# A change to a kernel

A Trainium2 kernel in Tile for eight cores. Each change is traced through the code before it is run; then its result is given, and at the end why.

## The inputs

From the reference program:

~~~python
D_MODEL = 1024
BATCH = 1
SEQ = 512
DEPTH = 2
N_META = 16
EXPAND = 2
D_INNER = EXPAND * D_MODEL
N_A = DEPTH // 2
N_B = DEPTH - N_A
GLA_HEADS = 4
GLA_DK_TOTAL = D_INNER // 2
GLA_HEAD_K = GLA_DK_TOTAL // GLA_HEADS
GLA_HEAD_V = D_INNER // GLA_HEADS
GLA_GATE_RANK = 16
GLA_GATE_NORMALIZER = 16.0
GLA_CHUNK = 16
GLA_IN_COLS = 2 * GLA_DK_TOTAL + D_INNER + GLA_GATE_RANK + D_INNER
FOX_HEADS = 16
FOX_HEAD_DIM = D_INNER // FOX_HEADS
FOX_BLOCK = 128
FOX_IN_COLS = 2 * D_INNER
KV_COLS = 2 * D_INNER + FOX_HEADS
RMS_EPS = 1e-6
NEG_INF = -1e30
kernel_name = "gla_fox_yoco_meta_hybrid"
_drawn_inputs = setup_float32
def setup_float32(seed: int = 0) -> dict:
    key = jax.random.key(0)
    ks = jax.random.split(key, 16)
    f32 = jnp.float32
    nrm = lambda k, shape, scale: jax.random.normal(k, shape, f32) * scale
    return {
        "x": nrm(ks[0], (BATCH, SEQ, D_MODEL), 1.0),
        "meta_tokens": nrm(ks[1], (N_META, D_MODEL), 1.0),
        "norm_g": 1.0 + nrm(ks[2], (DEPTH, D_MODEL), 0.02),
        "gla_w_in": nrm(ks[3], (N_A, D_MODEL, GLA_IN_COLS), D_MODEL ** -0.5),
        "gla_w_gate_up": nrm(ks[4], (N_A, GLA_GATE_RANK, GLA_DK_TOTAL), GLA_GATE_RANK ** -0.5),
        "gla_b_gate": nrm(ks[5], (N_A, GLA_DK_TOTAL), 0.02),
        "gla_head_norm_g": 1.0 + nrm(ks[6], (N_A, GLA_HEAD_V), 0.02),
        "gla_w_out": nrm(ks[7], (N_A, D_INNER, D_MODEL), 0.5 * D_INNER ** -0.5),
        "kv_norm_g": 1.0 + nrm(ks[8], (D_MODEL,), 0.02),
        "fox_w_kv": nrm(ks[9], (D_MODEL, KV_COLS), D_MODEL ** -0.5),
        "fox_b_forget": nrm(ks[10], (FOX_HEADS,), 0.02),
        "fox_w_in": nrm(ks[11], (N_B, D_MODEL, FOX_IN_COLS), D_MODEL ** -0.5),
        "fox_w_out": nrm(ks[12], (N_B, D_INNER, D_MODEL), 0.5 * D_INNER ** -0.5),
        "final_norm_g": 1.0 + nrm(ks[13], (D_MODEL,), 0.02),
    }
def setup_float32(seed=0):
    import zlib
    import numpy as np
    out = dict(_drawn_inputs(seed))
    spreads = {}
    factors = {'norm_g': 4.274,
     'gla_b_gate': 8.0,
     'gla_head_norm_g': 8.0,
     'kv_norm_g': 8.0,
     'fox_b_forget': 8.0,
     'final_norm_g': 2.746}
    for name, (base, spread) in spreads.items():
        noise = np.random.default_rng([zlib.crc32(name.encode()), seed]).standard_normal(out[name].shape)
        drawn = base * np.exp(spread * noise) if base else spread * noise
        out[name] = __import__('jax').numpy.asarray(drawn.astype(out[name].dtype))
    for name, factor in factors.items():
        out[name] = (out[name] * factor).astype(out[name].dtype)
    return out
def setup_inputs():
    return {k: jnp.asarray(v).astype(jnp.bfloat16) for k, v in setup_float32(0).items()}
~~~

## The kernel

This version passes the check below. Parts that the changes do not touch are left out, as marked.

~~~python
# ... lines 1 to 3 stand in the diff
import concourse.tile as tile
from concourse import mybir
ACT = mybir.ActivationFunctionType
ALU = mybir.AluOpType
BF = mybir.dt.bfloat16
F16 = mybir.dt.float16
F32 = mybir.dt.float32
U16 = mybir.dt.uint16
L = 528
HALF = 264
N = 88
M = 11
# ... lines 16 to 26 left out
QI, QD, QL32, QL64 = 0, N, 2 * N, 2 * N + 32
KD, KL64, KL32 = 2 * N + 56, 3 * N + 56, 3 * N + 120
ETOT = 3 * N + 152
# ... lines 30 to 32 left out
    cum = (j <= i).astype(np.float64)
# ... lines 34 to 43 left out
    rem = np.zeros((128, N))
# ... lines 45 to 47 left out
    off, cols, o = {}, [], 0
# ... lines 49 to 73 left out
    t[0, N + np.arange(16), np.arange(16)] = 1.0
    t[1, :, N] = 1.0
    return t.reshape(256, N + 1).astype(np.float16)
def _own_table():
    t = np.zeros((8, 128, 2 * M))
    m = np.arange(M)
    for c in range(8):
# ... lines 81 to 86 stand in the diff
    V, S, T, G = nc.vector, nc.scalar, nc.tensor, nc.gpsimd
    S.preload_act_table_set("natural_log_exp_and_others")
    o16, c16 = _consts16()
    o32, c32 = _consts32()
    d16 = nc.inline_tensor(c16, name="c16")
    d32 = nc.inline_tensor(c32, name="c32")
# ... lines 93 to 99 stand in the diff
        PS = ctx.enter_context(tc.psum_pool(name="ps", bufs=1))
        def bank(shape, dt=F32):
            return PS.tile(shape, dt, tag="mm", name="mm", bufs=8)
        cid = nc.sync.partition_id()
        head = cid // 2
        half = cid % 2
        xin = ins["x"]
        def q_sync(dst, src):
            nc.sync.dma_start(out=dst, in_=src)
        def wload(dst, src):
            nc.sync.dma_start(out=dst, in_=src.rearrange("(k p) c -> p k c", p=128))
        xt = [P.tile([N + 16, 1024], BF, name="x0"), P.tile([N, 1024], BF, name="x1"), P.tile([N, 1024], BF, name="x2")]
        S.dma_start(out=xt[0][N:N + 16, :], in_=ins["meta_tokens"][:, :])
        q_sync(xt[0][16:N, :], xin[0, bass.ds(half * 264, 72), :])
        q_sync(xt[0][0:16, :], xin[0, bass.ds(half * 248, 16), :])
        gw = ins["gla_w_in"]
        wk = P.tile([128, 8, 256], BF, name="wk", tag="wk")
        wq = P.tile([128, 8, 256], BF, name="wq", tag="wq")
        wv = P.tile([128, 8, 512], BF, name="wv", tag="wv")
        wr = P.tile([128, 8, 512], BF, name="wr", tag="wr")
        wg = P.tile([128, 8, 16], BF, name="wg")
        rows1 = P.tile([16, 128], BF, name="rows1")
        rows = P.tile([20, 128], BF, name="rows")
        kbf = P.tile([128, 128 + N], BF, name="kbf")
        hsel = P.tile([128, N + 1], F16, name="hsel")
        k16 = P.tile([128, c16.shape[1]], F16, name="k16")
        wup = P.tile([17, 256], BF, name="wup")
        k32 = P.tile([128, c32.shape[1]], F32, name="k32")
        S.dma_start(out=rows1[:], in_=ins["norm_g"][:, :].flatten().rearrange("(k p) -> k p", p=128))
# ... lines 129 to 139 stand in the diff
        G.dma_start(out=rows[0:8, :], in_=ins["kv_norm_g"][:].rearrange("(k p) -> k p", p=128))
        G.dma_start(out=rows[8:16, :], in_=ins["final_norm_g"][:].rearrange("(k p) -> k p", p=128))
        G.dma_start(out=rows[16:20, :], in_=ins["gla_head_norm_g"][:, :].flatten().rearrange("(k p) -> k p", p=128))
        wload(wq[:], gw[0, :, bass.ds(head * 256, 256)])
        q_sync(k32[:], d32[:, :])
        wload(wr[:, 0:4], gw[0, 0:512, bass.ds(head * 512 + 4112, 512)])
        wload(wr[:, 4:8], gw[0, 512:1024, bass.ds(head * 512 + 4112, 512)])
        wo1 = P.tile([128, 4, 1024], BF, name="wo1")
        nc.sync.dma_start(out=wo1[:], in_=ins["gla_w_out"][0, :, :].rearrange("(k p) c -> p k c", p=128))
        xo = [P.tile([N + M, 1024], BF, name="xo0"), P.tile([2 * M, 1024], BF, name="xo1"), P.tile([2 * M, 1024], BF, name="xo2")]
        q_sync(xo[0][0:16, :], ins["meta_tokens"][:, :])
        q_sync(xo[0][16:N, :], xin[0, 0:72, :])
        q_sync(xo[0][N:N + M, :], xin[0, bass.ds(cid * M + 248, M), :])
# ... lines 153 to 158 left out
        w2k = P.tile([128, 8, 256], BF, name="w2k")
        w2v = P.tile([128, 8, 258], BF, name="w2v")
        w2q = P.tile([128, 8, 256], BF, name="w2q")
        w2r = P.tile([128, 8, 256], BF, name="w2r")
# ... lines 163 to 167 left out
        with nc.allow_non_contiguous_dma(reason="two forget columns"):
            wload(w2v[:, :, 256:258], kvw[:, bass.ds(cid * 2 + 4096, 2)])
        bf_row = P.tile([1, 2], BF, name="bf_row")
        q_sync(bf_row[:], ins["fox_b_forget"][:].rearrange("(o c) -> o c", o=1))
        wo2 = P.tile([128, 2, 1024], BF, name="wo2", tag="wk")
        nc.sync.dma_start(out=wo2[:], in_=ins["fox_w_out"][0, :, :].rearrange("(k p) c -> p k c", p=128))
        def c16v(name, n=None, m=None):
            o, w = o16[name]
            return k16[0:(n or 128), o:o + (m or w)]
        def c32v(name):
            o, w = o32[name]
            return k32[0:N, o:o + w]
        id16 = c16v("id")
        idb = kbf[:, 0:128]
# ... lines 182 to 205 stand in the diff
        ktl = []
        gtl = []
        for b in range(3):
            t = P.tile([128, 2, 5, N], BF, name="ktd%d" % b)
            G.memset(t[:], 0.0)
            ktl.append(t)
            t = P.tile([17, N], F16, name="gtx%d" % b)
            V.memset(t[:], 1.0)
            gtl.append(t)
        KT = P.tile([128, 2, L], F16, name="KT")
        QT = P.tile([128, 2, L], F16, name="QT")
        SR = P.tile([128, 2, L], F16, name="SR")
        XH = P.tile([128, 8, L], F16, name="XH", tag="wv")
        V2 = [P.tile([N, 256], F16, name="V2_%d" % t) for t in range(6)]
        FL = [P.tile([N, 2], F32, name="FL%d" % t) for t in range(6)]
        CB = P.tile([128, 2, L], F32, name="CB", tag="wq")
        h1 = [P.tile([128, 8, 2 * M], F32, name="h1_%d" % j) for j in range(3)]
        rs1 = P.tile([128, 8, 128], F16, name="rs1")
        rs2 = P.tile([128, 8, 128], F16, name="rs2")
        ra = [P.tile([N, 1024], F16, name="ra%d" % j) for j in range(3)]
        rb = [P.tile([128, 8, 8, 2, M], F16, name="rb%d" % j) for j in range(3)]
        rc = [P.tile([N, 1024], F16, name="rc%d" % t) for t in range(6)]
        rd = [P.tile([128, 8, 8, M], BF, name="rd%d" % t) for t in range(6)]
        shared = [t[:] for t in [rs1, rs2] + ra + rb + rc + rd]
        cc = ctx.enter_context(
            tc.collective(replica_groups=[list(range(8))], shared_outs=shared, sems=20))
        def send(dst, src, sem, **kw):
            n = cc.remote_dma_broadcast_einops(dst, src, remote_sem=cc.sems[sem], **kw)
            cc.wait_inc(cc.sems[sem], n, acquire=[dst])
# ... lines 235 to 392 stand in the diff
                if s == 1:
                    terms.append((kt[:, :, 4, :], ql32[:]))
                if s == 2:
                    terms.append((kt[:, :, 3, :], ql64[:]))
                cnt = 0
                for lt, rt in terms:
# ... lines 399 to 419 stand in the diff
                T.matmul(op[:, c, :], d["vs"][:, c * 128:(c + 1) * 128], d["at"][:], start=True, stop=False)
                if b:
                    for i in range(2):
# ... lines 423 to 645 stand in the diff
~~~

## The check

Each version is built for the chip and then run in the instruction-level simulator with its race detector on. The run must end, and the outputs must be finite and agree with the reference within bounds. A version can fail by a data race, a semaphore race, a deadlock, NaN or inf, wrong values, a read of memory that it has not written, or a refusal by the build. The simulator fills memory that was never written with NaN and refuses most reads of bytes that still belong to an earlier tile. Tile gives a tile its slot at its first write; tiles of one tag take their slots in the order in which the code first writes them, while other ready work may be reordered; a deadlock over slots is found when the kernel is built.

## Change 1, to the kernel above

~~~diff
--- before.py
+++ after.py
@@ -1,3 +1,4 @@
+from contextlib import ExitStack
 import numpy as np
 import ml_dtypes
 import concourse.bass as bass
@@ -81,6 +82,60 @@
         t[c, c * M + m, m] = 1.0
         t[c, N + m, M + m] = 1.0
     return t.reshape(1024, 2 * M).astype(ml_dtypes.bfloat16)
+class Plan:
+    HOP = 0.2
+    def __init__(self, arrivals, resources):
+        self.free = {}
+        self.time = dict(arrivals)
+        self.res = {k: [0.0] * n for k, n in resources.items()}
+        self.chains = []
+    def add(self, gen, prio):
+        self.chains.append([prio, gen, 0.0, None, next(gen)])
+    def start(self, chain):
+        eng, dur, deps, acq, rel, sig = chain[4]
+        t = chain[2] + (self.HOP if chain[3] not in (None, eng) else 0.03)
+        t = max(t, self.free.get(eng, 0.0))
+        for d in deps:
+            if d not in self.time:
+                return None
+            t = max(t, self.time[d] + self.HOP)
+        need = {}
+        for a in acq:
+            need[a] = need.get(a, 0) + 1
+        for a, n in need.items():
+            if len(self.res[a]) < n:
+                return None
+            t = max(t, sorted(self.res[a])[n - 1] + self.HOP)
+        return t
+    def run(self):
+        while self.chains:
+            cand = [(self.start(c), i) for i, c in enumerate(self.chains)]
+            cand = [(t, i) for t, i in cand if t is not None]
+            assert cand, [c[4] for c in self.chains]
+            first = min(cand)[0]
+            t, i = min(((t, i) for t, i in cand if t <= first + 0.25), key=lambda x: (self.chains[x[1]][0], x[0]))
+            c = self.chains[i]
+            eng, dur, deps, acq, rel, sig = c[4]
+            end = t + dur
+            self.free[eng] = end
+            for a in acq:
+                self.res[a].sort()
+                self.res[a].pop(0)
+            for a in rel:
+                a, _, lag = a.partition("@")
+                self.res[a].append(end + float(lag or 0))
+            for a in sig:
+                a, _, lag = a.partition("@")
+                self.time[a] = end + float(lag or 0)
+            c[2], c[3] = end, eng
+            try:
+                c[4] = next(c[1])
+            except StopIteration:
+                self.chains.pop(i)
+def step(eng, dur, deps="", acq="", rel="", sig=""):
+    return eng, dur, deps.split(), acq.split(), rel.split(), sig.split()
+def pe(cols):
+    return cols / 2000.0
 def kernel(tc, ins, outs):
     nc = tc.nc
     out = outs[0]
@@ -93,7 +148,6 @@
     dbf = nc.inline_tensor(_constsbf(), name="cbf")
     dhalf = nc.inline_tensor(_half_table(), name="chalf")
     down = nc.inline_tensor(_own_table(), name="cown")
-    from contextlib import ExitStack
     with ExitStack() as ctx:
         P = ctx.enter_context(tc.sbuf_pool(name="persist", bufs=1))
         W = ctx.enter_context(tc.sbuf_pool(name="work", bufs=2))
@@ -129,11 +183,11 @@
         G.dma_start(out=kbf[:], in_=dbf[:, :])
         q_sync(hsel[:], dhalf[bass.ds(half * 128, 128), :])
         G.dma_start(out=wg[:], in_=gw[0, :, 4096:4112].rearrange("(k p) c -> p k c", p=128))
-        wload(wk[:], gw[0, :, bass.ds(head * 256 + 1024, 256)])
         G.dma_start(out=wup[0:16, :], in_=ins["gla_w_gate_up"][0, :, :])
         G.dma_start(out=wup[16:17, :], in_=ins["gla_b_gate"][:, :])
         q_sync(xt[1][:], xin[0, bass.ds(half * 264 + 72, N), :])
         q_sync(k16[:], d16[:, :])
+        wload(wk[:], gw[0, :, bass.ds(head * 256 + 1024, 256)])
         wload(wv[:, 0:4], gw[0, 0:512, bass.ds(head * 512 + 2048, 512)])
         wload(wv[:, 4:8], gw[0, 512:1024, bass.ds(head * 512 + 2048, 512)])
         q_sync(xt[2][:], xin[0, bass.ds(half * 264 + 160, N), :])
@@ -182,24 +236,19 @@
         negm = kbf[:, 128:128 + N]
         ones_bf = P.tile([128, 128], BF, name="ones_bf")
         V.memset(ones_bf[:], 1.0)
+        warm = P.tile([128, 512], BF, name="warm")
+        V.memset(warm[:], 1.0)
         ones_row = P.tile([1, 128], BF, name="ones_row")
         V.memset(ones_row[:], 1.0)
         epsc = P.tile([128, 1], F32, name="epsc")
         V.memset(epsc[:], EPS)
-        warm = P.tile([128, 512], BF, name="warm")
-        G.memset(warm[:], 1.0)
         wps = bank([128, 512])
-        for i in range(12):
+        for i in range(8):
             T.matmul(wps[:], ones_bf[:], warm[:], start=True, stop=True)
         gains = P.tile([128, 36], F32, name="gains")
         gps = bank([128, 16], BF)
         T.transpose(gps[:], rows1[:], idb[0:16, 0:16])
         V.tensor_copy(gains[:, 0:16], gps[:])
-        def more_gains():
-            gps2 = bank([128, 20], BF)
-            T.transpose(gps2[:], rows[:], idb[0:20, 0:20])
-            V.tensor_copy(gains[:, 16:36], gps2[:])
-            V.tensor_scalar_mul(ghead[:], gains[:, 32:36], 1.0 / 64.0)
         ghead = P.tile([128, 4], F32, name="ghead")
         sflag = P.tile([128, 1], F32, name="sflag")
         V.tensor_copy(sflag[:], hsel[:, N:N + 1])
@@ -235,158 +284,217 @@
         def rstd_from(dst, src, n, inv):
             S.activation(dst, src, ACT.Ln, bias=epsc[0:n, :], scale=inv)
             S.activation(dst, dst, ACT.Exp, bias=0.0, scale=-0.5)
-        def silu(dst, rp, shape, eng):
+        def silu(dst, rp, shape, eng, width, sig):
+            yield step("DVE", 0.07 + width * 1.04e-3, acq="sil", rel="ps")
             rcl = W.tile([128] + shape, F16, name="sil_r")
             V.tensor_scalar_max(rcl[:], rp, -80.0)
+            w = 0.1 + width * 0.83e-3
+            yield step("ACT", w)
             e = W.tile([128] + shape, F32, name="sil_e")
             S.activation(e[:], rcl[:], ACT.Exp, scale=-1.0)
+            yield step("ACT", w)
             S.activation(e[:], e[:], ACT.Ln, bias=1.0)
+            yield step("ACT", w)
             sg = W.tile([128] + shape, F16, name="sil_s")
             S.activation(sg[:], e[:], ACT.Exp, scale=-1.0)
+            if eng is V:
+                yield step("DVE", 0.07 + width * 0.55e-3, rel="sil", sig=sig)
+            else:
+                yield step("POOL", 0.1 + width * 2e-3, rel="sil", sig=sig)
             eng.tensor_mul(dst, rcl[:], sg[:])
-        def logsig(dst, src, shape, tag):
-            ab = W.tile(shape, F32, name=tag)
-            S.activation(ab[:], src, ACT.Abs)
-            S.activation(ab[:], ab[:], ACT.Exp, scale=-1.0)
-            S.activation(ab[:], ab[:], ACT.Ln, bias=1.0)
-            V.scalar_tensor_tensor(dst, src, 0.0, ab[:], op0=ALU.min, op1=ALU.subtract)
         B = [dict() for _ in range(3)]
+        def more_gains():
+            yield step("PE", 0.03, "rows", acq="ps")
+            gps2 = bank([128, 20], BF)
+            T.transpose(gps2[:], rows[:], idb[0:20, 0:20])
+            yield step("DVE", 0.18, rel="ps", sig="gains")
+            V.tensor_copy(gains[:, 16:36], gps2[:])
+            V.tensor_scalar_mul(ghead[:], gains[:, 32:36], 1.0 / 64.0)
         def prep(b):
             d = B[b]
             rows_n = N + 16 if b == 0 else N
+            if b == 0:
+                yield step("ACT", 1.04, "x0")
+            else:
+                yield step("DVE", 1.14, "x%d" % b)
             junk = W.tile([N + 16, 1024], BF, name="junk", tag="z")
-            rs = W.tile([N + 16, 1], F32, name="rs")
+            rs = P.tile([N + 16, 1], F32, name="rs%d" % b)
             if b == 0:
                 S.activation(junk[0:rows_n, :], xt[b][:], ACT.Square, accum_out=rs[0:rows_n, :])
             else:
                 V.tensor_tensor_reduce(out=junk[0:rows_n, :], in0=xt[b][:], in1=xt[b][:], op0=ALU.mult, op1=ALU.add, scale=1.0, scalar=0.0, accum_out=rs[0:rows_n, :])
+            yield step("ACT", 0.45)
             rstd_from(rs[0:rows_n, :], rs[0:rows_n, :], rows_n, 1.0 / 1024.0)
-            dg = W.tile([N + 16, N], F16, name="dg")
+            yield step("DVE", 0.15, "hsel k16")
+            dg = P.tile([N + 16, N], F16, name="dg%d" % b)
             pick = hsel[0:rows_n, 0:N] if b == 0 else id16[0:N, 0:N]
             V.tensor_scalar_mul(dg[0:rows_n, :], pick, rs[0:rows_n, :])
             xn = P.tile([128, 8, N], F16, name="xn%d" % b)
+            d["xn"] = xn
+            yield step("PE", pe(704), acq="ps ps")
+            tps = []
             for a in range(2):
                 tp = bank([128, 4, N])
+                tps.append(tp)
                 for k in range(4):
                     c = a * 4 + k
                     T.matmul(tp[:, k, :], xt[b][:, c * 128:(c + 1) * 128], dg[0:rows_n, :], start=True, stop=True)
-                V.tensor_mul(xn[:, a * 4:a * 4 + 4, :], tp[:], gains[:, a * 4:a * 4 + 4].unsqueeze(2).broadcast_to([128, 4, N]))
-            d["xn"] = xn
+            for a in range(2):
+                yield step("DVE", 0.43, rel="ps", sig="xn%d" % b if a else "")
+                V.tensor_mul(xn[:, a * 4:a * 4 + 4, :], tps[a][:], gains[:, a * 4:a * 4 + 4].unsqueeze(2).broadcast_to([128, 4, N]))
+        def gate(b):
+            d = B[b]
+            yield step("PE", pe(704), "xn%d wg" % b, acq="ps")
+            xn = d["xn"]
             gp = bank([16, N])
             for k in range(8):
                 T.matmul(gp[:], wg[:, k, :], xn[:, k, :], start=k == 0, stop=k == 7)
+            yield step("ACT", 0.13, rel="ps")
             gt = gtl[b]
             S.copy(gt[0:16, :], gp[:])
+            yield step("PE", pe(256), "wup", acq="ps")
             lg = bank([N, 256])
             T.matmul(lg[:], gt[:], wup[:], start=True, stop=True)
+            yield step("ACT", 0.27)
+            ab = P.tile([N, 256], F32, name="ab%d" % b)
+            S.activation(ab[:], lg[:], ACT.Abs)
+            yield step("ACT", 0.33)
+            S.activation(ab[:], ab[:], ACT.Exp, scale=-1.0)
+            yield step("ACT", 0.33)
+            S.activation(ab[:], ab[:], ACT.Ln, bias=1.0)
+            yield step("DVE", 0.34, rel="ps", sig="la%d" % b)
             la = P.tile([N, 256], F16, name="la%d" % b)
-            logsig(la[:], lg[:], [N, 256], "ab")
+            V.scalar_tensor_tensor(la[:], lg[:], 0.0, ab[:], op0=ALU.min, op1=ALU.subtract)
             d["la"] = la
         def kk(b):
             d = B[b]
-            xn = d["xn"]
+            yield step("PE", pe(16 * N), "xn%d wk" % b, acq="ps")
             kp = bank([128, 2, N])
             for c in range(2):
                 for k in range(8):
-                    T.matmul(kp[:, c, :], wk[:, k, c * 128:(c + 1) * 128], xn[:, k, :], start=k == 0, stop=k == 7)
+                    T.matmul(kp[:, c, :], wk[:, k, c * 128:(c + 1) * 128], d["xn"][:, k, :], start=k == 0, stop=k == 7)
+            yield step("ACT", 0.2, rel="ps", sig="ks%d" % b)
             ks = P.tile([128, 2, N], F16, name="ks%d" % b)
             S.copy(ks[:], kp[:])
             d["ks"] = ks
         def vv(b):
             d = B[b]
-            xn = d["xn"]
+            yield step("PE", pe(2048), "xn%d wv0" % b, acq="ps")
             vp = bank([N, 512])
-            for k in range(8):
-                T.matmul(vp[:], xn[:, k, :], wv[:, k, :], start=k == 0, stop=k == 7)
+            for k in range(4):
+                T.matmul(vp[:], d["xn"][:, k, :], wv[:, k, :], start=k == 0, stop=False)
+            yield step("PE", pe(2048), "wv1")
+            for k in range(4, 8):
+                T.matmul(vp[:], d["xn"][:, k, :], wv[:, k, :], start=False, stop=k == 7)
+            yield step("ACT", 0.48, rel="ps", sig="vs%d" % b)
             vs = P.tile([N, 512], F16, name="vs%d" % b)
             S.activation(vs[:], vp[:], ACT.Copy, scale=1.0 / 16.0)
             d["vs"] = vs
         def rem(b):
             d = B[b]
+            yield step("PE", pe(256 + 128 + 50), "la%d ks%d k16" % (b, b), acq="ps ps ps")
             la, ks = d["la"], d["ks"]
             er = bank([N, 256])
             T.matmul(er[:], c16v("trem", N), la[:], start=True, stop=True)
-            ers = W.tile([N, 256], F32, name="ers")
-            S.activation(ers[:], er[:], ACT.Exp)
             ktp = bank([N, 256], F16)
             for i in range(2):
                 T.transpose(ktp[:, i * 128:(i + 1) * 128], ks[:, i, :], id16)
-            kr = P.tile([N, 256], F16, name="kr%d" % b)
-            V.tensor_mul(kr[:], ktp[:], ers[:])
-            d["kr"] = kr
             dps = bank([128, 2])
             oe = o16["te"][0] + QI + N - 1
             for i in range(2):
                 T.matmul(dps[:, i:i + 1], la[:, i * 128:(i + 1) * 128], k16[0:N, oe:oe + 1], start=True, stop=True)
+            yield step("ACT", 0.27, acq="ers", rel="ps")
+            ers = W.tile([N, 256], F32, name="ers")
+            S.activation(ers[:], er[:], ACT.Exp)
+            yield step("DVE", 0.34, rel="ps ers", sig="kr%d" % b)
+            kr = P.tile([N, 256], F16, name="kr%d" % b)
+            V.tensor_mul(kr[:], ktp[:], ers[:])
+            d["kr"] = kr
+            yield step("ACT", 0.05, rel="ps", sig="dec%d" % b)
             dec = P.tile([128, 2], F32, name="dec%d" % b)
             S.activation(dec[:], dps[:], ACT.Exp)
             d["dec"] = dec
         def state(b):
             d = B[b]
-            st = P.tile([128, 2, 512], F16, name="st%d" % b)
+            yield step("PE", pe(1024), "kr%d vs%d" % (b, b), acq="ps ps")
+            sps = []
             for i in range(2):
                 sp = bank([128, 512])
                 T.matmul(sp[:], d["kr"][:, i * 128:(i + 1) * 128], d["vs"][:], start=True, stop=True)
+                sps.append(sp)
+            st = P.tile([128, 2, 512], F16, name="st%d" % b)
+            d["st"] = st
+            for i in range(2):
+                sig = "st%d" % b if i else ""
                 if b:
-                    V.scalar_tensor_tensor(st[:, i, :], B[b - 1]["st"][:, i, :], d["dec"][:, i:i + 1], sp[:], op0=ALU.mult, op1=ALU.add)
+                    yield step("DVE", 0.66, "st%d dec%d" % (b - 1, b), rel="ps", sig=sig)
+                    V.scalar_tensor_tensor(st[:, i, :], B[b - 1]["st"][:, i, :], d["dec"][:, i:i + 1], sps[i][:], op0=ALU.mult, op1=ALU.add)
                 elif i:
-                    S.copy(st[:, i, :], sp[:])
+                    yield step("ACT", 0.48, rel="ps", sig=sig)
+                    S.copy(st[:, i, :], sps[i][:])
                 else:
-                    V.tensor_copy(st[:, i, :], sp[:])
-            d["st"] = st
+                    yield step("DVE", 0.6, rel="ps", sig=sig)
+                    V.tensor_copy(st[:, i, :], sps[i][:])
         def handoff():
+            yield step("POOL", 0.1, "st2", sig="rs1@1.6")
             send(rs1[:], B[2]["st"][:].rearrange("p i (r f) -> p (i r) f", f=128), 0, rearrange="R p S f -> S p R f")
+            yield step("POOL", 1.1, "rs1")
             s2 = P.tile([128, 4, 2, 128], F16, name="s2")
             ev = rs1[:].rearrange("p (h s) f -> p h s f", s=2)[:, :, 0, :]
             G.tensor_copy(s2[:, :, 0, :], ev)
             G.tensor_copy(s2[:, :, 1, :], ev)
+            yield step("POOL", 0.1, sig="rs2@1.6")
             send(rs2[:], s2[:].rearrange("p h s f -> p (h s) f"), 1, rearrange="R p S f -> S p R f")
-            for b in range(1, 3):
-                sc = P.tile([128, 2], F32, name="sc%d" % b)
-                prev = B[b - 1].get("sc")
-                if prev is None:
-                    V.tensor_scalar_mul(sc[:], B[0]["dec"][:], sflag[:])
-                else:
-                    V.tensor_mul(sc[:], prev[:], B[b - 1]["dec"][:])
-                B[b]["sc"] = sc
+        def carry(b):
+            yield step("DVE", 0.13, "dec%d" % (b - 1) + (" sc1" if b == 2 else ""), sig="sc%d" % b)
+            sc = P.tile([128, 2], F32, name="sc%d" % b)
+            if b == 1:
+                V.tensor_scalar_mul(sc[:], B[0]["dec"][:], sflag[:])
+            else:
+                V.tensor_mul(sc[:], B[1]["sc"][:], B[1]["dec"][:])
+            B[b]["sc"] = sc
         def qq(b):
             d = B[b]
-            xn, la, ks = d["xn"], d["la"], d["ks"]
+            yield step("PE", pe(16 * N), "xn%d wq" % b, acq="ps")
             qp = bank([128, 2, N])
             for c in range(2):
                 for k in range(8):
-                    T.matmul(qp[:, c, :], wq[:, k, c * 128:(c + 1) * 128], xn[:, k, :], start=k == 0, stop=k == 7)
-            q = W.tile([128, 2, N], F16, name="qs")
+                    T.matmul(qp[:, c, :], wq[:, k, c * 128:(c + 1) * 128], d["xn"][:, k, :], start=k == 0, stop=k == 7)
+            yield step("ACT", 0.2, rel="ps", sig="q%d" % b)
+            q = P.tile([128, 2, N], F16, name="qs%d" % b)
             S.copy(q[:], qp[:])
+            d["q"] = q
+        def ee(b):
+            d = B[b]
+            yield step("PE", pe(2 * ETOT), "la%d k16" % b, acq="ps ps es")
             es = W.tile([128, 2, ETOT], F32, name="es")
+            d["es"] = es
             oe = o16["te"][0]
+            eps_ = []
             for i in range(2):
-                ee = bank([128, ETOT])
-                T.matmul(ee[:], la[:, i * 128:(i + 1) * 128], k16[0:N, oe:oe + ETOT], start=True, stop=True)
-                S.activation(es[:, i, :], ee[:], ACT.Exp)
-            qi = P.tile([128, 2, N], F16, name="qi%d" % b)
-            qx = P.tile([128, 2, N], F16, name="qx%d" % b)
-            qd = W.tile([128, 2, N], BF, name="qd")
-            ql32 = W.tile([128, 2, 32], BF, name="ql32")
-            ql64 = W.tile([128, 2, 24], BF, name="ql64")
-            kt = ktl[b]
+                et = bank([128, ETOT])
+                T.matmul(et[:], d["la"][:, i * 128:(i + 1) * 128], k16[0:N, oe:oe + ETOT], start=True, stop=True)
+                eps_.append(et)
+            for i in range(2):
+                yield step("ACT", 0.42, rel="ps", sig="es%d" % b if i else "")
+                S.activation(es[:, i, :], eps_[i][:], ACT.Exp)
+        def aa(b):
+            d = B[b]
+            ends = [(0, 32), (32, 64), (64, N)]
+            yield step("DVE", 0.75, "q%d es%d ks%d" % (b, b, b))
+            q, ks, es, kt = d["q"], d["ks"], d["es"], ktl[b]
+            qd = P.tile([128, 2, N], BF, name="qd%d" % b)
+            ql32 = P.tile([128, 2, 32], BF, name="ql32_%d" % b)
+            ql64 = P.tile([128, 2, 24], BF, name="ql64_%d" % b)
             V.tensor_mul(qd[:], q[:], es[:, :, QD:QD + N])
+            for s, (a, e) in enumerate(ends):
+                V.tensor_mul(kt[:, :, s, a:e], ks[:, :, a:e], es[:, :, KD + a:KD + e])
+            yield step("DVE", 0.6)
             V.tensor_mul(ql64[:], q[:, :, 64:N], es[:, :, QL64:QL64 + 24])
             V.tensor_mul(ql32[:], q[:, :, 32:64], es[:, :, QL32:QL32 + 32])
-            ends = [(0, 32), (32, 64), (64, N)]
-            for s, (a, e) in enumerate(ends):
-                V.tensor_mul(kt[:, :, s, a:e], ks[:, :, a:e], es[:, :, KD + a:KD + e])
             V.tensor_mul(kt[:, :, 3, 0:64], ks[:, :, 0:64], es[:, :, KL64:KL64 + 64])
             V.tensor_mul(kt[:, :, 4, 0:32], ks[:, :, 0:32], es[:, :, KL32:KL32 + 32])
-            V.tensor_mul(qi[:], q[:], es[:, :, QI:QI + N])
-            d["qi"], d["qx"] = qi, qx
-            for i in range(2):
-                V.tensor_scalar_mul(qx[:, i, :], qi[:, i, :], d["sc"][:, i:i + 1] if b else sflag[:])
-            d["qd"], d["ql32"], d["ql64"] = qd, ql32, ql64
-        def aa(b):
-            d = B[b]
-            kt, qd, ql32, ql64 = ktl[b], d["qd"], d["ql32"], d["ql64"]
-            ends = [(0, 32), (32, 64), (64, N)]
+            yield step("PE", 0.28, acq="ps")
             ap = bank([N, N])
             for s, (a, e) in enumerate(ends):
                 terms = [(kt[:, :, s, :], qd[:, :, a:e])]
@@ -399,21 +507,32 @@
                     for i in range(2):
                         cnt += 1
                         T.matmul(ap[:, a:e], lt[:, i, :], rt[:, i, :], start=cnt == 1, stop=cnt == 2 * len(terms))
+            yield step("DVE", 0.16, "k32", rel="ps", sig="at%d" % b)
             at = P.tile([N, N], F16, name="at%d" % b)
             V.tensor_mul(at[:], ap[:], c32v("tril"))
             d["at"] = at
+            yield step("DVE", 0.55, "sc%d" % b if b else "", rel="es", sig="qi%d" % b)
+            qi = P.tile([128, 2, N], F16, name="qi%d" % b)
+            qx = P.tile([128, 2, N], F16, name="qx%d" % b)
+            V.tensor_mul(qi[:], q[:], es[:, :, QI:QI + N])
+            for i in range(2):
+                V.tensor_scalar_mul(qx[:, i, :], qi[:, i, :], d["sc"][:, i:i + 1] if b else sflag[:])
+            d["qi"], d["qx"] = qi, qx
         def rr(b):
             d = B[b]
-            xn = d["xn"]
+            yield step("PE", pe(16 * N), "xn%d wr0 wr1" % b, acq="ps")
             rp = bank([128, 4, N])
             for c in range(4):
+                if c == 2:
+                    yield step("PE", pe(16 * N))
                 for k in range(8):
-                    T.matmul(rp[:, c, :], wr[:, k, c * 128:(c + 1) * 128], xn[:, k, :], start=k == 0, stop=k == 7)
+                    T.matmul(rp[:, c, :], wr[:, k, c * 128:(c + 1) * 128], d["xn"][:, k, :], start=k == 0, stop=k == 7)
             sr = P.tile([128, 4, N], F16, name="sr%d" % b)
-            silu(sr[:], rp[:], [4, N], V)
             d["sr"] = sr
+            yield from silu(sr[:], rp[:], [4, N], V, 4 * N, "sr%d" % b)
         def oy(b):
             d = B[b]
+            yield step("PE", pe(4 * N * (3 if b else 1)), "vs%d at%d qi%d" % (b, b, b) + (" st%d" % (b - 1) if b else "") + " rs2", acq="ps")
             s0 = rs2[:].rearrange("p (i r) f -> p i r f", i=2)
             op = bank([128, 4, N])
             for c in range(4):
@@ -423,223 +542,255 @@
                         T.matmul(op[:, c, :], B[b - 1]["st"][:, i, c * 128:(c + 1) * 128], d["qi"][:, i, :], start=False, stop=False)
                 for i in range(2):
                     T.matmul(op[:, c, :], s0[:, i, c, :], d["qx"][:, i, :], start=False, stop=i == 1)
+            yield step("ACT", 0.36)
             sq = W.tile([128, 4, N], BF, name="sq")
             S.activation(sq[:], op[:], ACT.Square)
+            yield step("DVE", 0.88, "sr%d gains" % b, rel="ps")
             u = W.tile([128, 4, N], F16, name="u")
             for c in range(4):
                 V.scalar_tensor_tensor(u[:, c, :], op[:, c, :], ghead[:, c:c + 1], d["sr"][:, c, :], op0=ALU.mult, op1=ALU.mult)
+            yield step("PE", 0.1, acq="ps")
             ssp = bank([N, 1])
             for c in range(4):
                 T.matmul(ssp[:], sq[:, c, :], ones_bf[:, 0:1], start=c == 0, stop=c == 3)
+            yield step("PE", pe(2048), "wo1", acq="ps")
+            ys = []
+            def ymm(hf):
+                y = bank([N, 512])
+                for c in range(4):
+                    T.matmul(y[:], u[:, c, :], wo1[:, c, hf * 512:(hf + 1) * 512], start=c == 0, stop=c == 3)
+                ys.append(y)
+            ymm(0)
+            yield step("ACT", 0.3, rel="ps")
             rs = W.tile([N, 1], F32, name="ors")
             rstd_from(rs[:], ssp[:], N, 1.0 / 512.0)
+            yield step("DVE", 0.07)
             V.tensor_scalar_mul(rs[:], rs[:], 64.0)
+            yield step("PE", pe(2048), acq="ps ya")
+            ymm(1)
             ya = W.tile([N, 1024], F16, name="ya", tag="ya")
-            for hf in range(2):
-                hs = slice(hf * 512, (hf + 1) * 512)
-                y = bank([N, 512])
-                for c in range(4):
-                    T.matmul(y[:], u[:, c, :], wo1[:, c, hs], start=c == 0, stop=c == 3)
-                if hf == 0:
-                    S.activation(ya[:, hs], y[:], ACT.Copy, scale=rs[:])
-                else:
-                    V.tensor_scalar_mul(ya[:, hs], y[:], rs[:])
+            yield step("ACT", 0.57, rel="ps")
+            S.activation(ya[:, 0:512], ys[0][:], ACT.Copy, scale=rs[:])
+            yield step("DVE", 0.66, rel="ps")
+            V.tensor_scalar_mul(ya[:, 512:1024], ys[1][:], rs[:])
+            yield step("POOL", 0.1, rel="ya@1.5", sig="ra%d@1.5" % b)
             send(ra[b][:], ya[:], 2 + b, rearrange="R (S t) f -> S (R t) f", sizes={"t": M})
-        def bcast_rstd(h, m):
-            sq = W.tile([128, 8, 2 * M], BF, name="hsq")
+        def rms_steps(h, m, out):
+            yield step("ACT", 0.2, rel="")
+            sq = W.tile([128, 8, 2 * M], BF, name="hsq", bufs=4)
             S.activation(sq[:, :, 0:m], h, ACT.Square)
+            yield step("PE", 0.2, acq="ps")
             sp = bank([128, m])
             for k in range(8):
                 T.matmul(sp[:], ones_bf[:], sq[:, k, 0:m], start=k == 0, stop=k == 7)
-            r = W.tile([128, 2 * M], F32, name="hr")
-            rstd_from(r[:, 0:m], sp[:], 128, 1.0 / 1024.0)
-            return r
+            yield step("ACT", 0.35, rel="ps")
+            rstd_from(out, sp[:], 128, 1.0 / 1024.0)
         def owner1(j):
             m = 2 * M
+            yield step("PE", 0.42, "ra%d xo" % j, acq="ps")
             hp = bank([128, 8, m])
             xsel = osel[0:N + M, :] if j == 0 else idb[0:m, 0:m]
             for k in range(8):
                 ks = slice(k * 128, (k + 1) * 128)
                 T.matmul(hp[:, k, :], xo[j][:, ks], xsel, start=True, stop=False)
                 T.matmul(hp[:, k, :], ra[j][:, ks], c16v("sel1", N), start=False, stop=True)
+            yield step("DVE", 0.25)
             V.tensor_copy(h1[j][:], hp[:])
-            r = bcast_rstd(hp[:], m)
-            xb = W.tile([128, 8, m], F16, name="xb")
+            r = P.tile([128, m], F32, name="hr%d" % j)
+            yield from rms_steps(hp[:], m, r[:])
+            yield step("DVE", 0.25, rel="ps")
+            xb = P.tile([128, 8, m], F16, name="xb%d" % j)
             V.tensor_mul(xb[:], h1[j][:], r[:].unsqueeze(1).broadcast_to([128, 8, m]))
+            yield step("POOL", 0.1, sig="rb%d@2.0" % j)
             send(rb[j][:].rearrange("p r k h t -> p r k (h t)"), xb[:], 5 + j, repeat="R p k t -> S p R k t")
         w2s = {}
-        def fold_gains():
-            for nm, w, g0 in (("k", w2k, 16), ("q", w2q, 8), ("r", w2r, 8), ("v", w2v, 16)):
-                t = w[:].bitcast(F16)
-                for k in range(8):
-                    V.tensor_scalar_mul(t[:, k, :], w[:, k, :], gains[:, g0 + k:g0 + k + 1])
-                w2s[nm] = t
+        def fold(nm, w, g0):
+            t = w[:].bitcast(F16)
+            w2s[nm] = t
+            for k in range(8):
+                yield step("DVE", 0.2, "gains w2" + nm, sig="f" + nm if k == 7 else "")
+                V.tensor_scalar_mul(t[:, k, :], w[:, k, :], gains[:, g0 + k:g0 + k + 1])
         def both(t, j):
             return t.rearrange("p c (h n) -> p c h n", h=2)[:, :, :, j * N:(j + 1) * N]
-        def proj(j):
+        def relay(j):
             dst = both(XH[:], j).rearrange("p k h (r t) -> p k h r t", t=M)
             for h in range(2):
+                yield step("DVE", 0.25, "rb%d" % j, sig="xh%d" % j if h else "")
                 V.tensor_copy(dst[:, :, h], rb[j][:, :, :, h, :].rearrange("p r k t -> p k r t"))
+        def proj(nm, j):
             x = both(XH[:], j)
-            ps = {}
-            for nm in ("k", "q", "r"):
-                pp = bank([128, 2, 2, N])
-                for c in range(2):
-                    for k in range(8):
-                        T.matmul(pp[:, c], w2s[nm][:, k, c * 128:(c + 1) * 128], x[:, k], start=k == 0, stop=k == 7)
-                if nm == "k":
-                    V.tensor_copy(both(KT[:], j), pp[:])
-                elif nm == "q":
-                    S.activation(both(QT[:], j), pp[:], ACT.Copy, scale=128.0 ** -0.5)
-                else:
-                    silu(both(SR[:], j), pp[:], [2, 2, N], G)
-            for h in range(2):
-                t = 3 * h + j
-                vf = bank([N, 258])
+            yield step("PE", pe(16 * 2 * N / 2), "xh%d f%s" % (j, nm), acq="ps")
+            pp = bank([128, 2, 2, N])
+            for c in range(2):
+                if c:
+                    yield step("PE", pe(16 * 2 * N / 2))
                 for k in range(8):
-                    T.matmul(vf[:], XH[:, k, t * N:(t + 1) * N], w2s["v"][:, k, :], start=k == 0, stop=False)
-                T.matmul(vf[:, 256:258], ones_row[:, 0:N], bf_row[:], start=False, stop=True)
-                logsig(FL[t][:], vf[:, 256:258], [N, 2], "fa")
-                S.copy(V2[t][:], vf[:, 0:256])
-        PP = {}
-        def scores(t):
+                    T.matmul(pp[:, c], w2s[nm][:, k, c * 128:(c + 1) * 128], x[:, k], start=k == 0, stop=k == 7)
+            if nm == "k":
+                yield step("DVE", 0.43, rel="ps", sig="K%d" % j)
+                V.tensor_copy(both(KT[:], j), pp[:])
+            elif nm == "q":
+                yield step("ACT", 0.36, rel="ps", sig="Q%d" % j)
+                S.activation(both(QT[:], j), pp[:], ACT.Copy, scale=128.0 ** -0.5)
+            else:
+                yield from silu(both(SR[:], j), pp[:], [2, 2, N], G, 4 * N, "SR%d" % j)
+        def vproj(t):
+            yield step("PE", pe(2100), "xh%d fv" % (t % 3), acq="ps")
+            vf = bank([N, 258])
+            for k in range(8):
+                T.matmul(vf[:], XH[:, k, t * N:(t + 1) * N], w2s["v"][:, k, :], start=k == 0, stop=False)
+            T.matmul(vf[:, 256:258], ones_row[:, 0:N], bf_row[:], start=False, stop=True)
+            yield step("ACT", 0.06)
+            ab = P.tile([N, 2], F32, name="fa%d" % t)
+            S.activation(ab[:], vf[:, 256:258], ACT.Abs)
+            yield step("ACT", 0.28, sig="V%d" % t)
+            S.copy(V2[t][:], vf[:, 0:256])
+            yield step("ACT", 0.25)
+            S.activation(ab[:], ab[:], ACT.Exp, scale=-1.0)
+            S.activation(ab[:], ab[:], ACT.Ln, bias=1.0)
+            yield step("DVE", 0.07, rel="ps", sig="FL%d" % t)
+            V.scalar_tensor_tensor(FL[t][:], vf[:, 256:258], 0.0, ab[:], op0=ALU.min, op1=ALU.subtract)
+        def cum(t):
             t0 = t * N
             mk = t0 + N
+            yield step("PE", 0.4, "FL%d k32" % t + (" CB%d" % (t - 1) if t else ""), acq="ps")
             cp = bank([128, 2, N])
             for h in range(2):
                 T.matmul(cp[:, h, :], FL[t][:, h:h + 1].broadcast_to([N, 128]), c32v("tf"), start=True, stop=True)
+            yield step("ACT", 0.45, rel="ps", sig="CB%d" % t)
             for h in range(2):
                 if t:
                     S.activation(CB[:, h, t0:mk], cp[:, h, :], ACT.Identity, bias=CB[:, h, t0 - 1:t0])
                 else:
                     S.copy(CB[:, h, t0:mk], cp[:, h, :])
-            ps = []
-            segs = [(0, min(mk, 5 * N))] + ([(5 * N, mk)] if mk > 5 * N else [])
-            for h in range(2):
-                z = W.tile([N, L], F32, name="z", tag="z")
-                mx = W.tile([N, 2], F32, name="mx")
-                for i, (a, e) in enumerate(segs):
-                    sp = bank([N, e - a])
-                    has = e == mk
-                    T.matmul(sp[:], QT[:, h, t0:mk], KT[:, h, a:e], start=True, stop=not has)
-                    if has:
-                        T.matmul(sp[:, t0 - a:e - a], idb[0:N, 0:N], negm[0:N, :], start=False, stop=True)
-                    V.tensor_tensor_reduce(out=z[:, a:e], in0=sp[:], in1=CB[0:N, h, a:e], op0=ALU.add, op1=ALU.max, scale=1.0, scalar=-3e38, accum_out=mx[:, i:i + 1])
-                if len(segs) == 2:
-                    V.tensor_max(mx[:, 0:1], mx[:, 0:1], mx[:, 1:2])
-                V.tensor_scalar_mul(mx[:, 0:1], mx[:, 0:1], -1.0)
-                p = W.tile([N, L], F16, name="p", bufs=4)
-                sm = W.tile([N, 1], F32, name="sm", bufs=4)
-                S.activation(p[:, 0:mk], z[:, 0:mk], ACT.Exp, bias=mx[:, 0:1], accum_out=sm[:])
-                V.reciprocal(sm[:], sm[:])
-                V.tensor_scalar_mul(p[:, 0:mk], p[:, 0:mk], sm[:])
-                ps.append(p)
-            PP[t] = ps
-        def pv(t):
+        PP = {}
+        U = {}
+        def scores(t, h):
             t0 = t * N
             mk = t0 + N
-            ps = PP[t]
-            op = bank([128, 2, N])
-            for h in range(2):
-                pt = bank([N, 6, N], F16)
-                for j in range(t + 1):
-                    T.transpose(pt[:, j, :], ps[h][:, j * N:(j + 1) * N], id16[0:N, 0:N])
-                pts = W.tile([N, 6, N], F16, name="pts")
-                V.tensor_copy(pts[:, 0:t + 1, :], pt[:, 0:t + 1, :])
-                for j in range(t + 1):
-                    T.matmul(op[:, h, :], V2[j][:, h * 128:(h + 1) * 128], pts[:, j, :], start=j == 0, stop=j == t)
-            u = W.tile([128, 2, N], F16, name="u2")
-            V.tensor_mul(u[:], op[:], SR[:, :, t0:mk])
+            segs = [(0, min(mk, 5 * N))] + ([(5 * N, mk)] if mk > 5 * N else [])
+            need = " ".join("K%d" % j for j in range(min(t, 2) + 1)) + " Q%d" % (t % 3)
+            yield step("PE", pe(mk + N), need, acq=" ".join(["ps"] * len(segs)))
+            sps = []
+            for a, e in segs:
+                sp = bank([N, e - a])
+                has = e == mk
+                T.matmul(sp[:], QT[:, h, t0:mk], KT[:, h, a:e], start=True, stop=not has)
+                if has:
+                    T.matmul(sp[:, t0 - a:e - a], idb[0:N, 0:N], negm[0:N, :], start=False, stop=True)
+                sps.append(sp)
+            yield step("DVE", 0.2 + mk * 1.04e-3, "CB%d" % t, acq="z", rel=" ".join(["ps"] * len(segs)))
+            z = W.tile([N, L], F32, name="z", tag="z")
+            mx = W.tile([N, 2], F32, name="mx", bufs=4)
+            for i, (a, e) in enumerate(segs):
+                V.tensor_tensor_reduce(out=z[:, a:e], in0=sps[i][:], in1=CB[0:N, h, a:e], op0=ALU.add, op1=ALU.max, scale=1.0, scalar=-3e38, accum_out=mx[:, i:i + 1])
+            if len(segs) == 2:
+                V.tensor_max(mx[:, 0:1], mx[:, 0:1], mx[:, 1:2])
+            V.tensor_scalar_mul(mx[:, 0:1], mx[:, 0:1], -1.0)
+            yield step("ACT", 0.3 + mk * 0.83e-3, acq="p", rel="z")
+            p = W.tile([N, L], F16, name="p", bufs=4)
+            sm = W.tile([N, 1], F32, name="sm", bufs=4)
+            S.activation(p[:, 0:mk], z[:, 0:mk], ACT.Exp, bias=mx[:, 0:1], accum_out=sm[:])
+            yield step("DVE", 0.2 + mk * 0.27e-3, sig="p%d%d" % (t, h))
+            V.reciprocal(sm[:], sm[:])
+            V.tensor_scalar_mul(p[:, 0:mk], p[:, 0:mk], sm[:])
+            PP[t, h] = p
+        def pv(t, h):
+            t0 = t * N
+            mk = t0 + N
+            yield step("PE", pe(mk), "p%d%d " % (t, h) + " ".join("V%d" % i for i in range(t + 1)), acq="ps", rel="p@0.2")
+            p = PP[t, h]
+            pt = bank([N, 6, N], F16)
+            for j in range(t + 1):
+                T.transpose(pt[:, j, :], p[:, j * N:(j + 1) * N], id16[0:N, 0:N])
+            yield step("DVE", 0.07 + mk * 0.53e-3, acq="pts", rel="ps")
+            pts = W.tile([N, 6, N], F16, name="pts")
+            V.tensor_copy(pts[:, 0:t + 1, :], pt[:, 0:t + 1, :])
+            yield step("PE", pe(mk), acq="ps", rel="pts")
+            op = bank([128, N])
+            for j in range(t + 1):
+                T.matmul(op[:], V2[j][:, h * 128:(h + 1) * 128], pts[:, j, :], start=j == 0, stop=j == t)
+            yield step("DVE", 0.16, "SR%d" % (t % 3), acq="u2", rel="ps", sig="u%d%d" % (t, h))
+            u = W.tile([128, N], F16, name="u2", bufs=4)
+            V.tensor_mul(u[:], op[:], SR[:, h, t0:mk])
+            U[t, h] = u
+        def y2(t):
+            yield step("PE", pe(1024), "u%d0 u%d1 wo2" % (t, t), acq="ps ya")
             yb = W.tile([N, 1024], F16, name="yb", tag="ya")
             for hf in range(2):
                 hs = slice(hf * 512, (hf + 1) * 512)
+                if hf:
+                    yield step("PE", pe(1024), acq="ps", rel="u2 u2")
                 y = bank([N, 512])
                 for i in range(2):
-                    T.matmul(y[:], u[:, i, :], wo2[:, i, hs], start=i == 0, stop=i == 1)
-                (S.copy if hf == 0 else V.tensor_copy)(yb[:, hs], y[:])
+                    T.matmul(y[:], U[t, i][:], wo2[:, i, hs], start=i == 0, stop=i == 1)
+                if hf == 0:
+                    y0 = y
+            yield step("ACT", 0.48, rel="ps")
+            S.copy(yb[:, 0:512], y0[:])
+            yield step("DVE", 0.6, rel="ps")
+            V.tensor_copy(yb[:, 512:1024], y[:])
+            yield step("POOL", 0.1, rel="ya@1.5", sig="rc%d@1.5" % t)
             send(rc[t][:], yb[:], 8 + t, rearrange="R (S t) f -> S (R t) f", sizes={"t": M})
         def owner2(t):
             j, h = t % 3, t // 3
+            yield step("PE", 0.2, "rc%d" % t, acq="ps")
             hp = bank([128, 8, M])
             for k in range(8):
                 T.matmul(hp[:, k, :], rc[t][:, k * 128:(k + 1) * 128], c16v("sel2", N), start=True, stop=True)
-            h2 = W.tile([128, 8, M], F32, name="h2")
+            yield step("DVE", 0.16, rel="ps")
+            h2 = P.tile([128, 8, M], F32, name="h2_%d" % t)
             V.tensor_add(h2[:], hp[:], h1[j][:, :, h * M:(h + 1) * M])
-            r = bcast_rstd(h2[:], M)
+            r = P.tile([128, M], F32, name="hr2_%d" % t)
+            yield from rms_steps(h2[:], M, r[:])
+            yield step("DVE", 0.35)
             V.tensor_mul(h2[:], h2[:], gains[:, 24:32].unsqueeze(2).broadcast_to([128, 8, M]))
-            xf = W.tile([128, 8, M], BF, name="xf")
-            V.tensor_mul(xf[:], h2[:], r[:, 0:M].unsqueeze(1).broadcast_to([128, 8, M]))
+            xf = P.tile([128, 8, M], BF, name="xf%d" % t)
+            V.tensor_mul(xf[:], h2[:], r[:].unsqueeze(1).broadcast_to([128, 8, M]))
+            yield step("POOL", 0.1, sig="rd%d@1.5" % t)
             send(rd[t][:], xf[:], 14 + t, repeat="R p k t -> S p R k t")
         def final(t):
+            yield step("DVE", 0.25, "rd%d" % t, acq="fin")
             xl = W.tile([128, 8, N], BF, name="xl")
             V.tensor_copy(xl[:].rearrange("p k (r t) -> p k r t", r=8), rd[t][:].rearrange("p r k t -> p k r t"))
+            yield step("PE", pe(1024), acq="ps")
             tp = bank([N, 1024], BF)
             for k in range(8):
                 T.transpose(tp[:, k * 128:(k + 1) * 128], xl[:, k, :], idb)
+            yield step("ACT", 0.48)
             ob = W.tile([N, 1024], BF, name="ob")
             S.copy(ob[:, 0:512], tp[:, 0:512])
+            yield step("DVE", 0.33, rel="ps")
             V.tensor_copy(ob[:, 512:1024], tp[:, 512:1024])
+            yield step("SP", 0.6, rel="fin@2.5")
             if t == 0:
                 nc.sync.dma_start(out=out[0, 0:72, :], in_=ob[16:N, :])
             else:
                 nc.sync.dma_start(out=out[0, t * N - 16:t * N + N - 16, :], in_=ob[:])
-        prep(0)
-        kk(0)
-        prep(1)
-        kk(1)
-        vv(0)
-        prep(2)
-        rem(0)
-        kk(2)
-        more_gains()
-        rem(1)
-        state(0)
-        vv(1)
-        rem(2)
-        state(1)
-        vv(2)
-        state(2)
-        handoff()
-        qq(0)
-        rr(0)
-        aa(0)
-        qq(1)
-        rr(1)
-        aa(1)
-        oy(0)
-        qq(2)
-        rr(2)
-        aa(2)
-        oy(1)
-        owner1(0)
-        oy(2)
-        owner1(1)
-        fold_gains()
-        proj(0)
-        owner1(2)
-        scores(0)
-        proj(1)
-        pv(0)
-        scores(1)
-        proj(2)
-        owner2(0)
-        pv(1)
-        scores(2)
-        scores(3)
-        pv(2)
-        owner2(1)
-        final(0)
-        scores(4)
-        pv(3)
-        owner2(2)
-        final(1)
-        scores(5)
-        pv(4)
-        owner2(3)
-        final(2)
-        pv(5)
-        owner2(4)
-        final(3)
-        owner2(5)
-        final(4)
-        final(5)
+        plan = Plan(
+            dict(x0=2.9, hsel=3.2, wg=4.0, x1=4.5, k16=5.1, wk=6.7, wup=6.0, wv0=8.3, wv1=9.9, x2=10.4, rows=10.4,
+                 wq=12.0, k32=12.3, wr0=13.9, wr1=15.5, wo1=18.7, xo=20.6, w2k=22.6, w2q=24.2, w2r=25.8, w2v=27.8,
+                 wo2=29.4),
+            dict(ps=8, es=2, ers=2, sil=2, ya=2, z=2, p=4, pts=2, u2=4, fin=2))
+        chains = []
+        for b in range(3):
+            chains += [prep(b), gate(b), kk(b), vv(b), rem(b), state(b)]
+        chains.append(handoff())
+        chains.append(more_gains())
+        chains += [carry(1), carry(2)]
+        for b in range(3):
+            chains += [oy(b), owner1(b), qq(b), ee(b), aa(b), rr(b)]
+        chains += [relay(j) for j in range(3)]
+        for nm, w, g0 in (("k", w2k, 16), ("q", w2q, 8), ("v", w2v, 16), ("r", w2r, 8)):
+            chains.append(fold(nm, w, g0))
+        for j in range(3):
+            chains += [proj("k", j), proj("q", j)]
+        for t in range(6):
+            chains += [cum(t), final(t), owner2(t), scores(t, 0), scores(t, 1), pv(t, 0), pv(t, 1), y2(t)]
+            chains += [vproj(t)]
+            if t < 3:
+                chains += [proj("r", t)]
+        for i, c in enumerate(chains):
+            plan.add(c, i)
+        with tc.manual_schedule():
+            plan.run()
~~~

### Trace

1. Hunks in order.
 - Import: `ExitStack` moves to the top.
 - `Plan`, `step`, `pe`: host-side Python that picks an emission order from estimated times and counted resources.
 - DMA order: the `wk` load moves behind `k16`.
 - Setup: `warm` is memset on V, and eight warm-up matmuls replace twelve.
 - Phases: each becomes a generator with `yield step(...)`. Many W tiles become P tiles per block (`rs`, `dg`, `ab`, `fa`, `qs`, `qd`, `ql32`, `ql64`, `hr`, `xb`, `h2`, `xf`). `u2` becomes [128, N] with 4 bufs, `mx` and `hsq` get 4 bufs, and the pv output becomes one bank per head.
 - Tail: the chain list is run in `tc.manual_schedule()`.

2. Does the plan mark a signal before its producer is emitted? `run` sets `self.time[a]` and then calls `next(c[1])` in the same pass, so the code behind a `yield` is emitted before another chain is considered. `rem` has `yield step("DVE", 0.34, rel="ps ers", sig="kr%d" % b)` and then `kr` and `d["kr"]`. `state` waits for "kr%d vs%d". Every reader therefore follows its writer in the trace.

3. Dictionary entries. `d["sc"]` comes from `carry(b)`, and `aa` waits "sc1" or "sc2"; b=0 uses `sflag`. `d["es"]` is set in `ee`, and `aa` waits "es%d". `d["xn"]` is set before "xn%d". `PP[t, h]` is set in the step signed "p%d%d", and `U[t, h]` in "u%d%d". `w2s[nm]` is set before the first yield of `fold`, which `add` executes. `ghead` is created before any generator runs, and "gains" is emitted before `u` in `oy`. All are bound.

4. Dependency names. x0 to x2, wv0, wv1, wr0, wr1, wo1, xo, w2k, w2q, w2r, w2v, wo2, rows, hsel, k16 and k32 are all in the arrivals. rs2, ra, rb, rc, rd, xh, K, Q, V, FL, CB, SR and u are signalled by chains. "rs1@1.6" is split at "@" before storing, so `rs1` is the key. No chain waits on a missing name.

5. PSUM count. prep acquires 2 and releases 1+1; gate 1+1 against 1+1; rem 3 against 1+1+1; state 2 against 1+1. oy acquires op, ssp, y0, y1 and releases after `u`, after rstd and after the two evacuations. scores(5) has mk=528 and segments (0,440) and (440,528): 2 acquired, 2 released. y2 matches as well. Eight banks suffice for the counted order.

6. Accumulation across a yield: `vv` opens a group for k 0 to 3 and yields before k 4 to 7. The Trainium skill's PSUM page says a starting matmul clears written bits over its own bank and quadrants. Other work emitted between uses other `bank` tiles, each a whole bank, so the partial sum in `vp` survives. `rr` yields between c=1 and c=2, where both earlier groups are complete. Values hold.

7. Bank sharing by two engines: in `owner1`, `V.tensor_copy(h1[j][:], hp[:])` and the ACT Square both read `hp`. In `vproj`, ACT and DVE read `vf`. Tile's dependencies serialize same-bank accesses of two engines, and the schedule fixes order without removing these waits.

8. Can the planner itself run dry? Scores take banks with K and Q while waiting for CB, which needs vproj and cum. scores(0,*) hold 2, and t=1 needs K1. `vproj(0)` stands before `scores(1,*)` in the list and needs only xh0 and fv. cum(0) comes first of its group. Holding all eight with scores would need K2; xh0 arrives with owner 0, well before xh2 by the relay order. No dry state is found, though the full timetable cannot be run by hand.

9. Slots the plan does not count: `sq`, `u` and `ors` in W with 2 bufs, three oy chains. Suppose all three become ready with rs2 at time 0. PE: op0 to 0.18, op1 to 0.70, op2 to 1.23. ACT: sq0 to 0.74, sq1 near 1.3, sq2 from 1.4. DVE: u0 from 0.94 to 1.82. ssp0, behind u0, comes near 2.0. So sq2 is emitted on ACT before the last reader of sq0, ssp0, is emitted on PE. Does this close a cycle?

10. ssp0 reads only `sq0` and `ones_bf` and takes a free bank. PE work ahead of it is op1 and op2, and neither needs anything behind sq2 on ACT. ACT waits, PE proceeds, and sq0's slot is freed. Whether a release traced later may serve an earlier first write is answered by printed code: the `wo2` DMA, tag "wk", bufs=1, stands before every `kk` matmul that reads `wk`, in the passing version and in this one. Step 9 is a stall, not by itself a deadlock.

11. `u` likewise: the third write, from about 2.7 on DVE, needs the end of ymm(1) of oy(0). PE: ymm(0) of oy(0) 2.0 to 3.1, ssp1 and ymm(0) of oy(1) to about 4.3. DVE's rs scale of oy(0) falls near 3.9. At 4.3 ymm(1) of oy(0) and ssp2 compete, and the lower index, oy(0), is taken. ymm(1) reads u0, already written, so it does not wait on u2. If ssp2 and ymm(0) of oy(2) came ahead of it, a cycle would exist; priorities prevent that in this estimate. A late sr2 only delays u2.

12. Other pools. junk shares tag z, but each has one instruction. sil, es, ers, z, p, pts, ya, fin and u2 are counted with limits equal to their bufs. `hsq` has 4 against short lives.

13. Operands: `rs` and `dg` cover 104 partitions, legal for 128. `xf` and `r[:]` have width M on both sides. `pt` is 6·88·2 = 1056 bytes, inside a bank. GpSimd touches only SBUF: its silu multiply reads `rcl` and `sg`. The new P tiles add several KiB per partition while the W copies go; the total cannot be formed from the printed lines.

14. Collectives: Pool sends follow one emission order built from constants, with no `cid` in it, so all cores issue them alike; no core waits for a send another has queued behind a different wait.

15. Weighing: no certain fault. The riskiest place is the uncounted `sq` and `u` slots in `oy`; `ssp0`'s sole data source `sq[:, c, :]` and oy(0)'s lower chain index close it. The forecast is a pass, with a slot deadlock as the main alternative.

Verdict before the run: it passes the check (chance of passing: 60 in 100).

### Result

The version deadlocked.

~~~text
concourse.bass_interp.DeadlockException: Deadlock detected!
Tile rs1_257 (needed by I-258, InstCustomDveAnt from kernel.py::325) is waiting for a slot of tag 'rs1' (without tag= or offset=, a tile's tag is its name) of pool 'persist' (bufs=1); all of that tag's slots are held by rs1_226.
Tile wo2_168 (needed by I-169, InstDMACopy from kernel.py::227) is waiting for a slot of tag 'wk' of pool 'persist' (bufs=1); all of that tag's slots are held by wk_112.
If the tiles on a line above must be live at the same time, raise bufs= for their tag or give some of them another tag.
Core 0, ins I-260, InstTensorScalarPtr from kernel.py::331 deadlocked waiting for instruction I-258, InstCustomDveAnt from kernel.py::325 to start in instruction I-260
Core 0, ins I-263, InstMatmult from kernel.py::341 deadlocked waiting for instruction I-260, InstTensorScalarPtr from kernel.py::331 to complete in instruction I-263
Core 0, ins I-264, InstMatmult from kernel.py::341 deadlocked waiting for instruction I-260, InstTensorScalarPtr from kernel.py::331 to complete in instruction I-264
Core 0, ins I-264, InstMatmult from kernel.py::341 deadlocked waiting for instruction I-263, InstMatmult from kernel.py::341 to start in instruction I-264
Core 0, ins I-265, InstMatmult from kernel.py::341 deadlocked waiting for instruction I-264, InstMatmult from kernel.py::341 to start in instruction I-265
Core 0, ins I-266, InstMatmult from kernel.py::341 deadlocked waiting for instruction I-263, InstM
~~~

## Trying a fix

The first line names two tiles of pool `persist` under one tag, `rs1`, with bufs=1. The holder, rs1_226, is the collective's receive tile `rs1 = P.tile([128, 8, 128], F16, name="rs1")`. The waiter, rs1_257, is `rs` of prep(1): the change turned the work tile `rs` into `P.tile(..., name="rs%d" % b)`, which reads "rs1" for b=1 and "rs2" for b=2. I-258 is its `V.tensor_tensor_reduce`; I-260 scales `dg`, and the matmuls from I-263 read `dg`. The shared tile stays live until `handoff`, which needs block 2's state and so block 1's, hence the cycle. The `wo2` line is a follower: it waits for `kk` to finish with `wk`. The message is cut after that. A repair can give the statistics tags of their own; renaming the prep tile leaves the shared buffers untouched and cures "rs2" with the same line. The other printed per-block names collide with nothing printed.

~~~diff
--- before.py
+++ after.py
@@ -319,5 +319,5 @@
                 yield step("DVE", 1.14, "x%d" % b)
             junk = W.tile([N + 16, 1024], BF, name="junk", tag="z")
-            rs = P.tile([N + 16, 1], F32, name="rs%d" % b)
+            rs = P.tile([N + 16, 1], F32, name="prs%d" % b)
             if b == 0:
                 S.activation(junk[0:rows_n, :], xt[b][:], ACT.Square, accum_out=rs[0:rows_n, :])
~~~

The tags become prs0, prs1 and prs2, each with one tile, so neither prep(1) nor prep(2) waits for a receive buffer. Two more small one-column tiles are allocated, which the space should bear. The main risk is a second deadlock that the first hid: `sq`, `u` and `ors` have two slots for three `oy` chains and are not counted by the plan. The estimated order leaves their releases ahead, so a pass is likelier than not. Chance of passing: 77 in 100.

The patched version passed the check.

The run confirms that the shared tag was the whole fault that the check found: one changed line, which renames the statistics tile of each of the three blocks, and the build and the simulator ran through; the patched version was not run on a chip. No second deadlock appeared over `sq`, `u` and `ors`. The patch cures the fault for the check, adds no ordering and gives up no part of the change. Renaming the two receive tiles instead would also part the tags, though no run tested that.

## Why change 1 failed

The rule comes from the message and from Tile's default: a tile without `tag=` or `offset=` takes its name as its tag, and equal tags in one pool share that tag's `bufs` slots, here one. The slot then passes on only after the holder's last use, which here depends on the newcomer's own output. Before the change `W.tile([N + 16, 1], F32, name="rs")` stood in another pool and under another name, and both protected it.

On a chip. The build stops while the instructions are being ordered, so no program exists and nothing reaches a chip.

The trace in hindsight. Step 12, "Other pools", and step 13 checked the W pool's counts and the partition ranges of the tiles moved to `P`, but no step compared their new names with names already in `P`. Step 13 took `rs` and `dg` as legal on size alone. Step 1 listed `rs` among the tiles moved to `P`, and `shared = [t[:] for t in [rs1, rs2] + ra + rb + rc + rd]` is printed; writing out "rs%d" for b = 0, 1, 2 would have met two of those names.

Step 15's "no certain fault" is false: the two equal tags stood in the printed code. It placed the slot risk in `sq` and `u` of `oy`, which the message does not name; the patched version keeps those lines and passes. Step 8's "No dry state" concerns the planner's own resources, which do not include `P` slots.

To carry over. When tiles move into a bufs=1 pool under formatted names, expand each name for every index and compare it with every name and tag already in that pool: an equal tag (the name, where neither `tag=` nor `offset=` is given) shares the one slot unless `bufs=` is raised for that tag, and deadlocks if the holder is released only after work that needs the newcomer.
